# A change to a kernel

A Trainium2 kernel in Tile for eight cores. Each change is traced through the code before it is run; then its result is given, and at the end why.

## The inputs

From the reference program:

~~~python
D_MODEL = 1024
BATCH = 1
SEQ = 1024
DEPTH = 2
N_META = 16
BLOCK = 128
MLA_HEADS = 4
Q_LORA = 256
KV_LORA = 256
QK_NOPE = 128
QK_ROPE = 64
QK_HEAD = QK_NOPE + QK_ROPE
V_HEAD = 128
MLA_WIDTH = MLA_HEADS * V_HEAD
RET_HEADS = 4
RET_HEAD = 128
RET_WIDTH = RET_HEADS * RET_HEAD
MIX_WIDTH = MLA_WIDTH + RET_WIDTH
IN_SIZES = (Q_LORA, KV_LORA, QK_ROPE, RET_WIDTH, RET_WIDTH, RET_WIDTH, RET_WIDTH)
N_IN = sum(IN_SIZES)
D_FF = -(-(8 * D_MODEL) // (3 * 256)) * 256
ROPE_BASE = 10000.0
EPS = 1e-6
NEG_INF = -1e30
kernel_name = "hybrid_mla_retention_swiglu"
_drawn_inputs = setup_float32
def setup_float32(seed: int = 0) -> dict:
    key = jax.random.key(0)
    ks = jax.random.split(key, 20)
    def w(k, shape, fan_in):
        return jax.random.normal(k, shape, jnp.float32) * fan_in ** -0.5
    def gain(k, shape):
        return 1.0 + 0.02 * jax.random.normal(k, shape, jnp.float32)
    return {
        "x": jax.random.normal(ks[0], (BATCH, SEQ, D_MODEL), jnp.float32),
        "meta_tokens": jax.random.normal(ks[1], (N_META, D_MODEL), jnp.float32),
        "attn_norm_g": gain(ks[2], (DEPTH, D_MODEL)),
        "w_in": w(ks[3], (DEPTH, D_MODEL, N_IN), D_MODEL),
        "q_a_norm_g": gain(ks[4], (DEPTH, Q_LORA)),
        "w_q_b": w(ks[5], (DEPTH, Q_LORA, MLA_HEADS * QK_HEAD), Q_LORA),
        "kv_a_norm_g": gain(ks[6], (DEPTH, KV_LORA)),
        "w_kv_b": w(ks[7], (DEPTH, KV_LORA, MLA_HEADS * (QK_NOPE + V_HEAD)), KV_LORA),
        "q_norm_g": gain(ks[8], (DEPTH, QK_HEAD)),
        "k_norm_g": gain(ks[9], (DEPTH, QK_HEAD)),
        "mla_out_norm_g": gain(ks[10], (DEPTH, MLA_WIDTH)),
        "ret_norm_g": gain(ks[11], (DEPTH, RET_WIDTH)),
        "ret_norm_b": 0.02 * jax.random.normal(ks[12], (DEPTH, RET_WIDTH), jnp.float32),
        "w_out": w(ks[13], (DEPTH, MIX_WIDTH, D_MODEL), MIX_WIDTH),
        "ffn_norm_g": gain(ks[14], (DEPTH, D_MODEL)),
        "w_gate_up": w(ks[15], (DEPTH, D_MODEL, 2 * D_FF), D_MODEL),
        "w_down": w(ks[16], (DEPTH, D_FF, D_MODEL), D_FF),
    }
def setup_float32(seed=0):
    import zlib
    import numpy as np
    out = dict(_drawn_inputs(seed))
    spreads = {}
    factors = {'q_a_norm_g': 4.605,
     'q_norm_g': 4.995,
     'k_norm_g': 4.458,
     'mla_out_norm_g': 3.331,
     'ret_norm_g': 6.061,
     'ret_norm_b': 5.621,
     'ffn_norm_g': 3.393}
    for name, (base, spread) in spreads.items():
        noise = np.random.default_rng([zlib.crc32(name.encode()), seed]).standard_normal(out[name].shape)
        drawn = base * np.exp(spread * noise) if base else spread * noise
        out[name] = __import__('jax').numpy.asarray(drawn.astype(out[name].dtype))
    for name, factor in factors.items():
        out[name] = (out[name] * factor).astype(out[name].dtype)
    return out
def setup_inputs():
    return {k: jnp.asarray(v).astype(jnp.bfloat16) for k, v in setup_float32(0).items()}
~~~

## The kernel

This version passes the check below. Parts that the changes do not touch are left out, as marked.

~~~python
import ml_dtypes
import numpy as np
import concourse.bass as bass
import concourse.tile as tile
from concourse import mybir
F32 = mybir.dt.float32
BF = mybir.dt.bfloat16
FH = mybir.dt.float16
ACT = mybir.ActivationFunctionType
ALU = mybir.AluOpType
AX = mybir.AxisListType
ALL = ("core_a", "core_b", "hbm")
GROUPS = [list(range(8))]
T = 130
EPS = 1e-6
NEG = -1e30
def input_shard_spec():
    return {"x": (None, ALL, None), "meta_tokens": (ALL, None)}
def host_tables():
    gam = 1.0 - 2.0 ** (-5.0 - np.arange(4, dtype=np.float64))
    lg = np.log(gam)
    idx = np.arange(128, dtype=np.float64)
    ks = 128.0 ** -0.5
    t = {}
    rope = np.zeros((8, 128, 4, T), np.float32)
    mask = np.zeros((8, 128, 1024), np.float32)
    coef = np.zeros((8, 128, 40), np.float32)
    mmask = np.full((8, 128, 64), NEG, np.float32)
    mdec = np.zeros((8, 128, 64), np.float32)
# ... lines 30 to 32 left out
    for c in range(8):
# ... lines 34 to 36 left out
        rope[c, :, 0] = np.tile(np.cos(am).T, (4, 1))
        rope[c, :, 1] = np.tile(np.sin(am).T, (4, 1))
        rope[c, :, 2] = np.tile(np.cos(ar).T, (2, 1))
        rope[c, :, 3] = np.tile(np.sin(ar).T, (2, 1))
# ... lines 41 to 43 left out
        coef[c, :, 32:40] = np.exp((15 - 2 * c - np.arange(2))[None, :] * lg[:, None]).reshape(1, 8) * ks
        for i in range(8):
            if i < j:
                coef[c, :, i * 4:i * 4 + 4] = np.exp(128.0 * lg * (j - 1 - i))[None]
        for h in range(4):
            for i in range(2):
                n = 2 * c + i
                mmask[c, h * 32 + 2:h * 32 + 32] = 0.0
                for k in range(n + 1):
                    mmask[c, h * 32 + i, h * 16 + k] = 0.0
# ... lines 54 to 69 stand in the diff
            for i in range(D // 2):
                m[b * D + i, b * D + i + D // 2] = -1.0
                m[b * D + i + D // 2, b * D + i] = 1.0
        return m
    r64, r128 = rot(64, 2), rot(128, 1)
    dup = np.zeros((128, 128))
# ... lines 76 to 78 left out
    rdup = np.zeros((128, 128))
# ... lines 80 to 87 left out
def kernel(tc, ins, outs):
    nc = tc.nc
    V, S, G, P, SY = nc.vector, nc.scalar, nc.gpsimd, nc.tensor, nc.sync
    tabs = {k: nc.inline_tensor(np.ascontiguousarray(v), name="tab_" + k) for k, v in host_tables().items()}
# ... lines 92 to 94 left out
    with ExitStack() as st:
        cp = st.enter_context(tc.sbuf_pool(name="cst", bufs=1))
# ... lines 97 to 99 left out
        def mm(shape=(128, 512), dt=F32, n=None):
            return pp.tile(list(shape), dt, name="mm", tag="mm", bufs=8)
        SH = {"kh16": ("x16", 2), "rv16": ("x16", 2), "qh16": ("x16", 2), "rk_": ("rn", 1), "rqn": ("rn", 1), "sqn": ("sqn", 1),
              "sqn2": ("sqn", 1), "xt": ("b2k", 2), "mt": ("b2k", 2), "sq": ("b2k", 2), "om": ("b2k", 2), "hT": ("hg", 1), "identf": ("on", 2),
              "sS0": ("aa", 1), "sS1": ("hg", 1)}
        def act(name, shape, dt, bufs=1):
            tag, bufs = SH.get(name, (name, bufs))
            return ap_.tile(list(shape), dt, name=name, tag=tag, bufs=bufs)
        def bc(ap, shape):
            return ap.to_broadcast(list(shape))
        st.enter_context(tc.manual_schedule(engines={mybir.EngineType.PE, mybir.EngineType.Activation, mybir.EngineType.DVE, mybir.EngineType.SP}))
        ones = cp.tile([128, 768], BF, name="ones")
        S.dma_start(out=ones[:], in_=tabs["ones"][:, :])
# ... lines 113 to 119 left out
        def warm(n):
            pw = mm([128, 512])
            for i in range(n):
                P.matmul(pw[:], dum[:, 0:128], dum[:], start=True, stop=True)
# ... lines 124 to 126 left out
        S.dma_start(out=mt[:], in_=ins["meta_tokens"][:, :])
        S.preload_act_table_set("natural_log_exp_and_others")
        rope = cp.tile([128, 4, T], F32, name="rope")
        G.dma_start(out=rope[:].rearrange("p a t -> p (a t)"), in_=tabs["rope"][bass.ds(pid * 128, 128), :])
        ga2 = cp.tile([12, 256], BF, name="ga2")
        V.memset(ga2[:], 0.0)
        gb = cp.tile([40, 128], BF, name="gb")
        off = {"k_norm_g": 8, "q_norm_g": 10}
        S.dma_start(out=ga2[0:4, 0:128], in_=ins["kv_a_norm_g"].rearrange("l (k p) -> (l k) p", p=128))
# ... lines 136 to 148 stand in the diff
            off[n] = r
            r += k
        ident = mats[:, 0:128]
        r64T, r128T, dupT, rdupT = [mats[:, 128 * i:128 * i + 128] for i in range(1, 5)]
        o1024, o256, o1 = [ones[:, 128 * i:128 * i + 128] for i in range(3)]
        opar = [ones[:, 384 + 128 * i:512 + 128 * i] for i in range(2)]
# ... lines 155 to 162 stand in the diff
        V.memset(pmz2[:], 0.0)
        qmz = cp.tile([128, 3, 4, 32], FH, name="qmz")
        V.memset(qmz[:], 0.0)
        sz = cp.tile([128, 2, 128], FH, name="sz")
# ... lines 167 to 173 stand in the diff
            pg = mm([128, w_, n], BF)
            for i in range(w_):
                P.transpose(pg[:, i], g_[:, 128 * i:128 * i + 128], identb[0:n, 0:n])
            V.tensor_copy(out=gf[:], in_=pg[:])
            return gf[:].rearrange("p w n -> p (w n)")
        def diags(a, b):
            for i in range(a, b):
                V.tensor_scalar(diag[:, i, :], ident, pc[:, i:i + 1], None, op0=ALU.mult)
        h = cp.tile([128, 8, T], F32, name="h")
        warm(5)
# ... lines 184 to 189 left out
        V.tensor_copy(out=h[:, 0:4, 0:128], in_=pst[0][:])
        S.copy(h[:, 4:8, 0:128], pst[1][:])
        V.tensor_copy(out=h[:, :, 128:130], in_=psm[:])
        GN = gains("ga1", ga1, 16)
        def ring(name, shape, tag="ring", bufs=7):
            return wp.tile(list(shape), BF, name=name, tag=tag, bufs=bufs)
        queue = []
        def wdma(out, in_, after=None):
            d = SY.dma_start(out=out, in_=in_)
            queue.append(d)
            if after is not None:
                tc.add_manual_dep(d.ins, after.ins.name, mybir.DependencyInfo(mybir.DependencyClass.Sync, mybir.DependencyReason.DATA),
                                  reason="behind the exchange")
            if len(queue) > 3:
# ... lines 204 to 210 stand in the diff
            wkv = wp.tile([128, 2, 1024], BF, name="wkv", tag="wkv", bufs=1)
            wdma(wkv[:], ins["w_kv_b"][l].rearrange("(k p) n -> p k n", p=128))
            wdma(wa[:, :, 0:256], win[:, :, 0:256])
            wq = wp.tile([128, 2, 768], BF, name="wq", tag="wq", bufs=1)
# ... lines 215 to 223 stand in the diff
                        wdma(wq[:, k, 0:512].rearrange("p (h d) -> p h d", h=4), wqs[:, k, :, 0:128])
                        wdma(wq[:, k, 512:768].rearrange("p (h d) -> p h d", h=4), wqs[:, k, :, 128:192])
# ... lines 226 to 234 stand in the diff
            wg = ins["w_gate_up"][l].rearrange("(k p) n -> p k n", p=128)
            for i in range(11):
                t = ring("wg%d" % i, [128, 8, 512], *tags.get("g%d" % i, ("ring", 7)))
                wdma(t[:, :, 0:256], wg[:, :, 256 * i:256 * i + 256], after if i == 0 else None)
                wdma(t[:, :, 256:512], wg[:, :, 2816 + 256 * i:2816 + 256 * i + 256])
# ... lines 240 to 247 left out
        def powm(o, i, eps):
            S.activation(o, i, ACT.Ln, bias=epsc[:, 0:1] if eps == EPS else epsc[:, 1:2])
            S.activation(o, o, ACT.Exp, scale=-0.5)
        GRP = ((0, 3), (3, 3), (6, 2))
        class Norm:
# ... lines 253 to 264 left out
            def scale(self, a, n, eng):
                eng.tensor_tensor(self.hg[:, a:a + n, 0:self.TT], h[:, a:a + n, 0:self.TT],
                                bc(self.gain[:, a:a + n].unsqueeze(2), [128, n, self.TT]), op=ALU.mult)
            def finish(self):
                TT = self.TT
                warm(4)
                hn = act("hn", [128, 8, T], FH)
# ... lines 272 to 276 left out
                for k in (6, 7):
                    V.scalar_tensor_tensor(hn[:, k, 0:TT], h[:, k, 0:TT], self.gain[:, k:k + 1], rs[:, 0:TT], op0=ALU.mult, op1=ALU.mult)
                return hn
        def lin(ps, w, c0, n, src, t0, t1):
            for k in range(8):
                P.matmul(ps, w[:, k, c0:c0 + n], src[:, k, t0:t1], start=k == 0, stop=k == 7)
# ... lines 283 to 285 left out
        na.feed(4, 4)
        na.sums(0, 4)
# ... lines 288 to 294 stand in the diff
            hn = na.finish()
            KT = wp.tile([128, 2, 8, 3, T], FH, name="KT", tag="kt", bufs=1)
            VA = wp.tile([128, 8, 512], FH, name="VA", tag="vu", bufs=2)
            UA = wp.tile([128, 8, 528], FH, name="UA", tag="vu", bufs=2)
            if first:
                dg = iter(range(0, 32, 4))
            def diag_step():
                if first:
                    i = next(dg, None)
                    if i is not None:
                        diags(i, i + 4)
            ko, qo = off["k_norm_g"], off["q_norm_g"]
            go, bo = off["ret_norm_g"] + 4 * l, off["ret_norm_b"] + 4 * l
            def two(t, j, TT):
                if isinstance(t, list):
                    return t[j][:, :, 0:TT]
                return t[:, j, 0:2 * T].rearrange("p (a t) -> p a t", a=2)[:, :, 0:TT]
            def linear(w_, nm_, TT, js, pb):
                for j in js:
                    for i in range(2):
                        lin(two(pb, j, TT)[:, i], w_[nm_], 256 * j + 128 * i, 128, hn, 0, TT)
# ... lines 316 to 318 left out
            cqn = act("cqn", [128, 2, T], FH)
# ... lines 320 to 389 left out
            for j in range(2):
# ... lines 391 to 397 left out
                for p_ in range(2):
                    sl = slice(64 * p_, 64 * p_ + 64)
# ... lines 400 to 405 left out
            with tc.collective(replica_groups=GROUPS, shared_outs=[KT[:], VA[:], mallv[:]], sems=4, stream="kv") as cc:
                inc = []
                for j in range(2):
                    inc.append(cc.remote_dma_broadcast_einops(KT[:, j].rearrange("p r a t -> p r (a t)"),
                                                              ksend[:, j].rearrange("p a t -> p (a t)"),
                                                              remote_sem=cc.sems[j], repeat="R p f -> S p R f"))
                i3 = cc.remote_dma_broadcast_einops(mallv[0:16, :], mvsend[:], remote_sem=cc.sems[3], repeat="R p f -> S (R p) f")
                inc.append(cc.remote_dma_broadcast_einops(VA[:], vsend[:], remote_sem=cc.sems[2], repeat="R p f -> S p R f"))
                for j in range(2):
# ... lines 415 to 510 stand in the diff
            sgb = act("sgb", [128, 4, T], F32)
            srt = act("srt", [128, 4, 128], FH)
            def rq_lin(j):
                ps = mm([128, 2, T])
                for i in range(2):
                    lin(ps[:, i, 0:TQ], w["rq"], 256 * j + 128 * i, 128, hn, 0, TQ)
                V.tensor_copy(out=qh16[:, 2 * j:2 * j + 2, 0:TQ], in_=ps[:, :, 0:TQ])
            def rq_rot(j):
                pr = rot(qh16, j, TQ)
                t1 = act("t1", [128, 2, T], F32, bufs=2)
                t2 = act("t2", [128, 2, T], F32, bufs=2)
                V.tensor_tensor(t1[:, :, 0:TQ], qh16[:, 2 * j:2 * j + 2, 0:TQ], bc(rope[:, 2:3, 0:TQ], [128, 2, TQ]), op=ALU.mult)
                V.tensor_tensor(t2[:, :, 0:TQ], pr[:, :, 0:TQ], bc(rope[:, 3:4, 0:TQ], [128, 2, TQ]), op=ALU.mult)
                V.tensor_tensor(qh[:, 2 * j:2 * j + 2, 0:TQ], t1[:, :, 0:TQ], t2[:, :, 0:TQ], op=ALU.add)
                G.tensor_tensor(qx[:, 2 * j:2 * j + 2], qh[:, 2 * j:2 * j + 2, 0:128], xi.rearrange("p (h t) -> p h t", h=4)[:, 2 * j:2 * j + 2],
                                op=ALU.mult)
            def rg_lin(j):
                ps = mm([128, 2, T])
                for i in range(2):
                    lin(ps[:, i, 0:TQ], w["rg"], 256 * j + 128 * i, 128, hn, 0, TQ)
                V.tensor_scalar(sg[:, 2 * j:2 * j + 2, 0:TQ], ps[:, :, 0:TQ], -40.0, None, op0=ALU.max)
            def silu_gate(j):
                th = act("th", [128, 2, T], F32, bufs=2)
                sj = sg[:, 2 * j:2 * j + 2, 0:TQ]
                S.activation(th[:, :, 0:TQ], sj, ACT.Exp, scale=-1.0)
                S.activation(th[:, :, 0:TQ], th[:, :, 0:TQ], ACT.Ln, bias=1.0)
                S.activation(th[:, :, 0:TQ], th[:, :, 0:TQ], ACT.Exp, scale=-1.0)
                G.tensor_tensor(sj, th[:, :, 0:TQ], sj, op=ALU.mult)
                G.tensor_tensor(sgb[:, 2 * j:2 * j + 2, 0:TQ], sj, bc(GB[:, bo + 2 * j:bo + 2 * j + 2].unsqueeze(2), [128, 2, TQ]), op=ALU.mult)
                G.tensor_tensor(sj, sj, bc(GB[:, go + 2 * j:go + 2 * j + 2].unsqueeze(2), [128, 2, TQ]), op=ALU.mult)
# ... lines 541 to 545 left out
            sc = float(192.0 ** 0.5)
            mo = off["mla_out_norm_g"] + 4 * l
            mx = act("mx", [128, 4], F32)
            smm = act("smm", [128, 4, 16], F32)
            nb = act("nb", [128, 4], F32)
# ... lines 551 to 553 left out
            hd = {}
            def metascores():
                psm_ = mm([128, 4, 16])
                for hh in range(4):
                    P.matmul(psm_[:, hh, :], qn[:, hh, 0:128], KT[:, hh // 2, :, hh % 2, 128:130], start=True, stop=False)
                    P.matmul(psm_[:, hh, :], qrz[:, hh, 0:128], KT[:, hh // 2, :, 2, 128:130], start=False, stop=True)
                V.tensor_reduce(mx[:], psm_[:], axis=AX.X, op=ALU.max)
                S.copy(smm[:], psm_[:])
            def scores(hh):
                mh = act("mh", [128, 2], F32, bufs=2)
                sS = act("sS%d" % (hh % 2), [128, 1024], F32)
                for a in range(2):
                    pS = mm([128, 512])
# ... lines 567 to 574 stand in the diff
                S.activation(pr_[:], hd["S", hh][:], ACT.Exp, bias=nb[:, hh:hh + 1], scale=sc, accum_out=ssum[:, hh:hh + 1])
                S.activation(pmz2[:, hh % 2, 0:16], smm[:, hh, :], ACT.Exp, bias=nb[:, hh:hh + 1], scale=sc, accum_out=ssum[:, 4 + hh:5 + hh])
                s_ = ssum[:, hh:hh + 1]
                hd["P", hh] = pr_
            def turn(hh):
                pT = mm([128, 8, 128], FH)
                for i in range(8):
                    P.transpose(pT[:, i, :], hd["P", hh][:, 128 * i:128 * i + 128], ident)
                P.transpose(hd["X"][:, hh, :], pmz2[:, hh % 2, :], ident)
# ... lines 584 to 587 left out
                hd["T", hh] = (pt, ptm)
            def values(hh):
                pt, ptm = hd["T", hh]
                po = hd["O"][:, hh, :]
                P.matmul(po, ptm[:], mallv[:, 128 * hh:128 * hh + 128], start=True, stop=False)
                for i in range(8):
                    P.matmul(po, pt[:, i, :], VA[:, i, 128 * hh:128 * hh + 128], start=False, stop=i == 7)
            def rms_rows(po_, l2, ss, nm):
                junk = act("osq", [128, 128], BF, bufs=2)
# ... lines 597 to 614 stand in the diff
            def stack(src, nm, n=128):
                ps = mm([128, 128])
                for hh in range(4):
                    P.matmul(ps[:], reph[0:n, 128 * hh:128 * hh + 128], src[0:n, 128 * hh:128 * hh + 128], start=hh == 0, stop=hh == 3)
                b = act(nm, [128, 128], FH)
                V.tensor_copy(out=b[:], in_=ps[:])
                return b
            def gnorm(po_, nh, nm):
                st_ = act("gst", [128, 4, 6], F32, bufs=2)
# ... lines 624 to 629 left out
                def done():
# ... lines 631 to 639 left out
            def metatok():
                um = act("um", [128, 2, 4, 16], FH)
# ... lines 642 to 651 left out
            def metastate():
                kvm = hd["kvm"]
                pu0 = mm([128, 4, 128])
                for i in range(4):
                    P.matmul(pu0[:, i, :], kvm[:, i, :], kvm[:, 4 + i, :], start=True, stop=True)
                u0 = act("u0", [128, 4, 128], FH)
                S.copy(u0[:], pu0[:])
                return u0
            def state(u0):
# ... lines 661 to 665 left out
                sst = act("sst", [128, 4, 128], FH)
                S.copy(sst[:], pst_[:])
                return sst
            def cross(sst):
                por = mm([128, 4, 128])
                for i in range(4):
                    P.matmul(por[:, i, :], srt[:, i, :], rv[:, i, :], start=True, stop=False)
                    P.matmul(por[:, i, :], qx[:, i, :], sst[:, i, :], start=False, stop=True)
                return gnorm(por, 4, "orn")
            def yret(orn):
                prT = mm([128, 4, 128], FH)
                for i in range(4):
                    P.transpose(prT[:, i, :], orn[:, i, :], ident)
                tt = act("tt", [128, 4, 128], F32)
# ... lines 680 to 688 stand in the diff
                    P.matmul(pm_[:, hh, :], qm[1], KT[:, hh // 2, :, 2, 128:130], start=False, stop=True)
                smq = act("smq", [128, 64], F32)
                mq = act("mq", [128, 2], F32)
                V.tensor_tensor(smq[:], pm_[:].rearrange("p h k -> p (h k)"), mmask, op=ALU.add)
                V.tensor_reduce(mq[:, 0:1], smq[:], axis=AX.X, op=ALU.max)
                V.tensor_scalar(mq[:, 1:2], mq[:, 0:1], -sc, None, op0=ALU.mult)
# ... lines 695 to 728 stand in the diff
            def acc3():
                return [mm([128, 3, T]) for g in range(3)]
            pg3 = []
            def wout(ks, gs=(0, 1, 2)):
                if not pg3:
                    pg3.extend(acc3())
                for g in gs:
                    o0, n = GRP[g]
# ... lines 737 to 746 stand in the diff
                rq_rot(1)
                rg_lin(0)
                silu_gate(0)
            hd["X"] = mm([128, 8, 128], FH)
# ... lines 751 to 763 stand in the diff
            scores(2)
# ... lines 765 to 829 stand in the diff
                    nf.scale(o0, n, (G, V)[g])
            warm(3)
            for o0, n in GRP:
                nf.sums(o0, n)
# ... lines 834 to 875 left out
        V.tensor_copy(out=identf[:], in_=identb)
# ... lines 877 to 895 left out
        with tc.collective(replica_groups=GROUPS, shared_outs=evs, sems=4, stream="o") as cc:
            inc = [cc.remote_dma_broadcast_einops(evs[q], om[:, q, :], remote_sem=cc.sems[q], repeat="R p f -> S p R f") for q in range(4)]
            for q in range(4):
                cc.wait_inc(cc.sems[q], inc[q], acquire=[evs[q]])
        for q in range(4):
            SY.dma_start(out=out[0].rearrange("(r p) f -> p r f", p=128)[:, :, 256 * q:256 * q + 256], in_=evs[q])
~~~

## The check

Each version is built for the chip and then run in the instruction-level simulator with its race detector on. The run must end, and the outputs must be finite and agree with the reference within bounds. A version can fail by a data race, a semaphore race, a deadlock, NaN or inf, wrong values, a read of memory that it has not written, or a refusal by the build. The simulator fills memory that was never written with NaN and refuses most reads of bytes that still belong to an earlier tile. Tile gives a tile its slot at its first write; tiles of one tag take their slots in the order in which the code first writes them, while other ready work may be reordered; a deadlock over slots is found when the kernel is built.

## Change 1, to the kernel above

~~~diff
--- before.py
+++ after.py
@@ -54,16 +54,16 @@
                     mdec[c, h * 32 + i, h * 16 + k] = np.exp((n - 15) * lg[h])
     t["rope"] = rope.reshape(8 * 128, 4 * T)
     t["mask"] = mask.reshape(8 * 128, 1024).astype(ml_dtypes.bfloat16)
-    t["percore"] = np.concatenate([coef, mmask, mdec], 2).reshape(8 * 128, 168)
+    zeta = np.stack([np.exp((127 - idx) * lg[h]) * ks for h in range(4)], 1)
+    t["percore"] = np.concatenate([coef, mmask, mdec, np.broadcast_to(zeta[None], (8, 128, 4)).astype(np.float32)], 2).reshape(8 * 128, 172)
     d = idx[None, :] - idx[:, None]
     dec = np.stack([np.where(d >= 0, np.exp(np.maximum(d, 0) * lg[h]), 0.0) * ks for h in range(4)], 1)
     xi = np.broadcast_to(np.stack([np.exp((idx + 1) * lg[h]) for h in range(4)])[None], (128, 4, 128))
-    zeta = np.stack([np.exp((127 - idx) * lg[h]) * ks for h in range(4)], 1)
     reph = np.zeros((128, 4, 128))
     for h in range(4):
         for k in range(16):
             reph[k, h, h * 16 + k] = 1.0
-    t["cst"] = np.concatenate([a.reshape(128, -1) for a in (dec, xi, zeta, reph)], 1).astype(np.float16)
+    t["cst"] = np.concatenate([a.reshape(128, -1) for a in (dec, xi, reph)], 1).astype(np.float16)
     def rot(D, n):
         m = np.zeros((128, 128))
         for b in range(n):
@@ -136,13 +136,13 @@
         SY.dma_start(out=ga2[8:10, 0:192], in_=ins["k_norm_g"][:, :])
         mats = cp.tile([128, 640], FH, name="mats")
         S.dma_start(out=mats[:], in_=tabs["mats"][:, :])
-        pc = cp.tile([128, 168], F32, name="pc")
+        pc = cp.tile([128, 172], F32, name="pc")
         G.dma_start(out=pc[:], in_=tabs["percore"][bass.ds(pid * 128, 128), :])
         mask = cp.tile([128, 1024], BF, name="mask")
         G.dma_start(out=mask[:], in_=tabs["mask"][bass.ds(pid * 128, 128), :])
         S.dma_start(out=ga2[4:8, 0:128], in_=ins["q_a_norm_g"].rearrange("l (k p) -> (l k) p", p=128))
         S.dma_start(out=ga2[10:12, 0:192], in_=ins["q_norm_g"][:, :])
-        cst = cp.tile([128, 1540], FH, name="cst")
+        cst = cp.tile([128, 1536], FH, name="cst")
         r = 0
         for n, k in (("mla_out_norm_g", 8), ("ret_norm_g", 8), ("ret_norm_b", 8), ("ffn_norm_g", 16)):
             G.dma_start(out=gb[r:r + k, :], in_=ins[n].rearrange("l (k p) -> (l k) p", p=128))
@@ -155,8 +155,8 @@
         identb = ones[:, 640:768]
         dec = cst[:, 0:512]
         xi = cst[:, 512:1024]
-        reph = cst[:, 1028:1540]
-        mzeta, mmask, mdec = pc[:, 32:40], pc[:, 40:104], pc[:, 104:168]
+        reph = cst[:, 1024:1536]
+        mzeta, mmask, mdec, zeta = pc[:, 32:40], pc[:, 40:104], pc[:, 104:168], pc[:, 168:172]
         qrz = cp.tile([128, 4, T], FH, name="qrz")
         V.memset(qrz[:], 0.0)
         pmz2 = cp.tile([128, 2, 128], FH, name="pmz2")
@@ -167,7 +167,6 @@
         V.memset(sz[:], 0.0)
         mallv = cp.tile([128, 512], FH, name="mallv")
         G.memset(mallv[:], 0.0)
-        zeta = cp.tile([128, 4], F32, name="zeta")
         diag = cp.tile([128, 32, 128], FH, name="diag")
         def gains(nm, g_, n, w_=1):
             gf = cp.tile([128, w_, n], F32, name=nm + "f")
@@ -204,7 +203,7 @@
                 tc.add_manual_dep(d.ins, queue[-4].ins.name, mybir.DependencyInfo(mybir.DependencyClass.Sync, mybir.DependencyReason.DATA),
                                   reason="bounded queue")
         def wload(l):
-            w = {}
+            w = {"late": []}
             win = ins["w_in"][l].rearrange("(k p) n -> p k n", p=128)
             wa = wp.tile([128, 8, 576], BF, name="wa", tag="wa", bufs=1)
             wdma(wa[:, :, 256:576], win[:, :, 256:576])
@@ -215,9 +214,16 @@
             w["a"], w["kv"], w["q"] = wa, wkv, wq
             for i, nm in ((1, "rk"), (2, "rv"), (0, "rq"), (3, "rg")):
                 t = ring("w" + nm, [128, 8, 512])
-                for k in (0, 4):
+                w[nm] = t
+                def rload(k, t=t, i=i):
                     wdma(t[:, k:k + 4], win[:, k:k + 4, 576 + 512 * i:1088 + 512 * i])
-                w[nm] = t
+                if l == 0 and nm != "rk":
+                    w["late"] += [lambda f=rload: f(0), lambda f=rload: f(4)]
+                    if nm == "rv":
+                        w["late"].append(lambda: wdma(cst[:], tabs["cst"][:, :]))
+                else:
+                    rload(0)
+                    rload(4)
                 if nm == "rk":
                     wqs = ins["w_q_b"][l].rearrange("(k p) (h d) -> p k h d", p=128, h=4)
                     for k in range(2):
@@ -226,9 +232,14 @@
             wo = ins["w_out"][l].rearrange("(k p) n -> p k n", p=128)
             for i in range(2):
                 t = ring("wo%d" % i, [128, 4, 1024])
+                w["o%d" % i] = t
+                kk = 4 * i if l == 0 else 4 - 4 * i
                 for k in (0, 2):
-                    wdma(t[:, k:k + 2], wo[:, 4 - 4 * i + k:6 - 4 * i + k, :])
-                w["o%d" % i] = t
+                    f = lambda t=t, k=k, kk=kk: wdma(t[:, k:k + 2], wo[:, kk + k:kk + k + 2, :])
+                    if l == 0:
+                        w["late"].append(f)
+                    else:
+                        f()
             return w
         def fload(l, w, after):
             tags = {"g5": ("kt", 1), "g6": ("vu", 2), "g7": ("vu", 2), "d4": ("kt", 1)}
@@ -288,7 +299,6 @@
         na.sums(4, 4)
         na.scale(0, 3, V)
         na.scale(3, 3, V)
-        S.dma_start(out=cst[:], in_=tabs["cst"][:, :])
         for l in range(2):
             first = l == 0
             TQ = T if first else 128
@@ -415,96 +425,97 @@
                     cc.wait_inc(cc.sems[j], inc[j], acquire=[KT[:, j]])
                 cc.wait_inc(cc.sems[3], i3, acquire=[mallv[:]])
                 cc.wait_inc(cc.sems[2], inc[2], acquire=[VA[:]])
+            for f in w["late"]:
+                f()
             pqr = mm([128, 2, T])
-            for j in range(2):
-                for k in range(2):
-                    P.matmul(pqr[:, j, 0:TQ], w["q"][:, k, 512 + 128 * j:640 + 128 * j], cqn[:, k, 0:TQ], start=k == 0, stop=k == 1)
-            S.activation(sqr[:, :, 0:TQ], pqr[:, :, 0:TQ], ACT.Square)
-            pq = [mm([128, 2, T]), mm([128, 2, T])]
-            for j in range(2):
-                for i in range(2):
-                    hh = 2 * j + i
+            pq = [None, None]
+            def q_lin():
+                for j in range(2):
                     for k in range(2):
-                        P.matmul(two(pq, j, TQ)[:, i], w["q"][:, k, hh * 128:hh * 128 + 128], cqn[:, k, 0:TQ], start=k == 0, stop=k == 1)
-                S.activation(sqn2[:, 2 * j:2 * j + 2, 0:TQ], two(pq, j, TQ), ACT.Square)
-            prk.append(mm([128, 2, T]))
-            linear(w, "rk", T, (0, 1) if first else (1,), prk)
-            diag_step()
-            diag_step()
-            for j in range(2):
+                        P.matmul(pqr[:, j, 0:TQ], w["q"][:, k, 512 + 128 * j:640 + 128 * j], cqn[:, k, 0:TQ], start=k == 0, stop=k == 1)
+                S.activation(sqr[:, :, 0:TQ], pqr[:, :, 0:TQ], ACT.Square)
+                for j in range(2):
+                    pq[j] = mm([128, 2, T])
+                    for i in range(2):
+                        hh = 2 * j + i
+                        for k in range(2):
+                            P.matmul(two(pq, j, TQ)[:, i], w["q"][:, k, hh * 128:hh * 128 + 128], cqn[:, k, 0:TQ], start=k == 0, stop=k == 1)
+                    S.activation(sqn2[:, 2 * j:2 * j + 2, 0:TQ], two(pq, j, TQ), ACT.Square)
+            def q_sum():
+                for j in range(2):
+                    psq = mm([128, 2, T])
+                    for i in range(2):
+                        P.matmul(psq[:, i, 0:TQ], o1, sqn2[:, 2 * j + i, 0:TQ], start=True, stop=False)
+                        P.matmul(psq[:, i, 0:TQ], opar[i], sqr[:, j, 0:TQ], start=False, stop=True)
+                    powm(rqn[:, 2 * j:2 * j + 2, 0:TQ], psq[:, :, 0:TQ], 192 * EPS)
+            def q_norm():
+                for j in range(2):
+                    V.scalar_tensor_tensor(qn[:, 2 * j:2 * j + 2, 0:TQ], two(pq, j, TQ), GA[:, qo + l:qo + l + 1],
+                                           rqn[:, 2 * j:2 * j + 2, 0:TQ], op0=ALU.mult, op1=ALU.mult)
+                for p_ in range(2):
+                    sl = slice(64 * p_, 64 * p_ + 64)
+                    V.scalar_tensor_tensor(qr16[sl, :, 0:TQ], pqr[sl, :, 0:TQ], GA[sl, 12 + qo + l:13 + qo + l], rqn[sl, p_::2, 0:TQ],
+                                           op0=ALU.mult, op1=ALU.mult)
+            def q_rope():
+                prt = mm([128, 2, T])
+                for j in range(2):
+                    P.matmul(prt[:, j, 0:TQ], r64T, qr16[:, j, 0:TQ], start=True, stop=True)
+                t1 = act("t1", [128, 2, T], F32, bufs=2)
+                t2 = act("t2", [128, 2, T], F32, bufs=2)
+                V.tensor_tensor(t1[:, :, 0:TQ], qr16[:, :, 0:TQ], bc(rope[:, 0:1, 0:TQ], [128, 2, TQ]), op=ALU.mult)
+                V.tensor_tensor(t2[:, :, 0:TQ], prt[:, :, 0:TQ], bc(rope[:, 1:2, 0:TQ], [128, 2, TQ]), op=ALU.mult)
+                for p_ in range(2):
+                    sl = slice(64 * p_, 64 * p_ + 64)
+                    V.tensor_tensor(qrz[sl, p_::2, 0:TQ], t1[sl, :, 0:TQ], t2[sl, :, 0:TQ], op=ALU.add)
+            def rk_lin(j):
+                if j or first:
+                    while len(prk) <= j:
+                        prk.append(mm([128, 2, T]))
+                    linear(w, "rk", T, (j,), prk)
+            def rk_copy(j):
                 S.copy(kh16[:, 2 * j:2 * j + 2, :], two(prk, j, T))
             def rot(src, j, TT):
                 pr = mm([128, 2, T])
                 for i in range(2):
                     P.matmul(pr[:, i, 0:TT], r128T, src[:, 2 * j + i, 0:TT], start=True, stop=True)
                 return pr
-            def rope_out(o, ps, pr, j, TT, eng):
+            def rk_rope(j):
+                pr = rot(kh16, j, T)
                 t1 = act("t1", [128, 2, T], F32, bufs=2)
                 t2 = act("t2", [128, 2, T], F32, bufs=2)
-                V.tensor_tensor(t1[:, :, 0:TT], ps, bc(rope[:, 2:3, 0:TT], [128, 2, TT]), op=ALU.mult)
-                V.tensor_tensor(t2[:, :, 0:TT], pr[:, :, 0:TT], bc(rope[:, 3:4, 0:TT], [128, 2, TT]), op=ALU.mult)
-                eng.tensor_tensor(o[:, 2 * j:2 * j + 2, 0:TT], t1[:, :, 0:TT], t2[:, :, 0:TT], op=ALU.add)
-            prv = [mm([128, 2, T]), mm([128, 2, T])]
-            for j in range(2):
-                pr = rot(kh16, j, T)
-                rope_out(kh, two(prk, j, T), pr, j, T, V)
-            for j in range(2):
-                psq = mm([128, 2, T])
+                V.tensor_tensor(t1[:], two(prk, j, T), bc(rope[:, 2:3, :], [128, 2, T]), op=ALU.mult)
+                V.tensor_tensor(t2[:], pr[:], bc(rope[:, 3:4, :], [128, 2, T]), op=ALU.mult)
+                V.tensor_tensor(kh[:, 2 * j:2 * j + 2, :], t1[:], t2[:], op=ALU.add)
+            def rv_lin(j):
+                pv_ = mm([128, 2, T])
                 for i in range(2):
-                    P.matmul(psq[:, i, 0:TQ], o1, sqn2[:, 2 * j + i, 0:TQ], start=True, stop=False)
-                    P.matmul(psq[:, i, 0:TQ], opar[i], sqr[:, j, 0:TQ], start=False, stop=True)
-                powm(rqn[:, 2 * j:2 * j + 2, 0:TQ], psq[:, :, 0:TQ], 192 * EPS)
-            linear(w, "rv", T, (0,), prv)
-            S.copy(rv16[:, 0:2, :], two(prv, 0, T))
-            for j in range(2):
-                V.scalar_tensor_tensor(qn[:, 2 * j:2 * j + 2, 0:TQ], two(pq, j, TQ), GA[:, qo + l:qo + l + 1],
-                                       rqn[:, 2 * j:2 * j + 2, 0:TQ], op0=ALU.mult, op1=ALU.mult)
-            for p_ in range(2):
-                sl = slice(64 * p_, 64 * p_ + 64)
-                V.scalar_tensor_tensor(qr16[sl, :, 0:TQ], pqr[sl, :, 0:TQ], GA[sl, 12 + qo + l:13 + qo + l], rqn[sl, p_::2, 0:TQ],
-                                       op0=ALU.mult, op1=ALU.mult)
-            linear(w, "rv", T, (1,), prv)
-            S.copy(rv16[:, 2:4, :], two(prv, 1, T))
-            diag_step()
-            diag_step()
+                    lin(pv_[:, i], w["rv"], 256 * j + 128 * i, 128, hn, 0, T)
+                S.copy(rv16[:, 2 * j:2 * j + 2, :], pv_[:])
             usend = act("usend", [128, 528], FH)
-            G.tensor_tensor(usend[:, 512:520].rearrange("p (h t) -> p h t", h=4), kh[:, :, 128:130],
-                            mzeta.rearrange("p (h t) -> p h t", h=4), op=ALU.mult)
-            G.tensor_copy(out=usend[:, 520:528].rearrange("p (h t) -> p h t", h=4), in_=rv16[:, :, 128:130])
             kz = act("kz", [128, 4, 128], FH)
             rv = act("rv", [128, 4, 128], FH)
-            pkt = mm([128, 4, 128], FH)
-            for i in range(4):
-                P.transpose(pkt[:, i, :], kh[:, i, 0:128], ident)
-            if first:
-                V.tensor_copy(out=zeta[:], in_=cst[:, 1024:1028])
-            V.tensor_tensor(kz[:], pkt[:], bc(zeta[:, 0:4].unsqueeze(2), [128, 4, 128]), op=ALU.mult)
-            pv2 = mm([128, 4, 128], FH)
-            for i in range(4):
-                P.transpose(pv2[:, i, :], rv16[:, i, 0:128], ident)
-            S.copy(rv[:], pv2[:])
-            pu = mm([128, 4, 128])
-            for i in range(4):
-                P.matmul(pu[:, i, :], kz[:, i, :], rv[:, i, :], start=True, stop=True)
-            ucp = S.copy(usend[:, 0:512], pu[:].rearrange("p a f -> p (a f)"))
-            with tc.collective(replica_groups=GROUPS, shared_outs=[UA[:]], sems=1, stream="u") as cc:
-                i2 = cc.remote_dma_broadcast_einops(UA[:], usend[:], remote_sem=cc.sems[0], repeat="R p f -> S p R f")
-                cc.wait_inc(cc.sems[0], i2, acquire=[UA[:]])
-            fload(l, w, ucp)
-            diag_step()
-            prt = mm([128, 2, T])
-            for j in range(2):
-                P.matmul(prt[:, j, 0:TQ], r64T, qr16[:, j, 0:TQ], start=True, stop=True)
-            t1 = act("t1", [128, 2, T], F32, bufs=2)
-            t2 = act("t2", [128, 2, T], F32, bufs=2)
-            V.tensor_tensor(t1[:, :, 0:TQ], qr16[:, :, 0:TQ], bc(rope[:, 0:1, 0:TQ], [128, 2, TQ]), op=ALU.mult)
-            V.tensor_tensor(t2[:, :, 0:TQ], prt[:, :, 0:TQ], bc(rope[:, 1:2, 0:TQ], [128, 2, TQ]), op=ALU.mult)
-            for p_ in range(2):
-                sl = slice(64 * p_, 64 * p_ + 64)
-                V.tensor_tensor(qrz[sl, p_::2, 0:TQ], t1[sl, :, 0:TQ], t2[sl, :, 0:TQ], op=ALU.add)
-            diag_step()
-            if first:
-                GB = gains("gb", gb, 40)
+            def u_k():
+                pkt = mm([128, 4, 128], FH)
+                for i in range(4):
+                    P.transpose(pkt[:, i, :], kh[:, i, 0:128], ident)
+                V.tensor_tensor(kz[:], pkt[:], bc(zeta.unsqueeze(2), [128, 4, 128]), op=ALU.mult)
+            def u_v():
+                pv2 = mm([128, 4, 128], FH)
+                for i in range(4):
+                    P.transpose(pv2[:, i, :], rv16[:, i, 0:128], ident)
+                S.copy(rv[:], pv2[:])
+                G.tensor_tensor(usend[:, 512:520].rearrange("p (h t) -> p h t", h=4), kh[:, :, 128:130],
+                                mzeta.rearrange("p (h t) -> p h t", h=4), op=ALU.mult)
+                G.tensor_copy(out=usend[:, 520:528].rearrange("p (h t) -> p h t", h=4), in_=rv16[:, :, 128:130])
+            def u_send():
+                pu = mm([128, 4, 128])
+                for i in range(4):
+                    P.matmul(pu[:, i, :], kz[:, i, :], rv[:, i, :], start=True, stop=True)
+                ucp = S.copy(usend[:, 0:512], pu[:].rearrange("p a f -> p (a f)"))
+                with tc.collective(replica_groups=GROUPS, shared_outs=[UA[:]], sems=1, stream="u") as cc:
+                    i2 = cc.remote_dma_broadcast_einops(UA[:], usend[:], remote_sem=cc.sems[0], repeat="R p f -> S p R f")
+                    cc.wait_inc(cc.sems[0], i2, acquire=[UA[:]])
+                fload(l, w, ucp)
             qh16 = act("qh16", [128, 4, T], FH)
             qx = act("qx", [128, 4, 128], FH)
             sg = act("sg", [128, 4, T], F32)
@@ -567,8 +578,8 @@
                     P.matmul(pS[:], qn[:, hh, 0:128], KT[:, hh // 2, 4 * a:4 * a + 4, hh % 2, 0:128], start=True, stop=False)
                     P.matmul(pS[:], qrz[:, hh, 0:128], KT[:, hh // 2, 4 * a:4 * a + 4, 2, 0:128], start=False, stop=True)
                     V.tensor_tensor_reduce(out=sS[:, 512 * a:512 * a + 512], in0=pS[:], in1=mask[:, 512 * a:512 * a + 512], scale=1.0,
-                                           scalar=mh[:, 0:1] if a else mx[:, hh:hh + 1], op0=ALU.add, op1=ALU.max, accum_out=mh[:, a:a + 1])
-                V.tensor_scalar(nb[:, hh:hh + 1], mh[:, 1:2], -sc, None, op0=ALU.mult)
+                                           scalar=mx[:, hh:hh + 1], op0=ALU.add, op1=ALU.max, accum_out=mh[:, a:a + 1])
+                V.tensor_scalar(nb[:, hh:hh + 1], mh[:, 1:2], mh[:, 0:1], -sc, op0=ALU.max, op1=ALU.mult)
                 hd["S", hh] = sS
             def probs(hh):
                 pr_ = act("pr_", [128, 1024], FH, bufs=2)
@@ -597,18 +608,14 @@
                 S.activation(junk[:], po_, ACT.Square, scale=128.0 ** -0.5, accum_out=ss)
                 S.activation(ss, ss, ACT.Ln, bias=l2)
                 S.activation(ss, ss, ACT.Exp, scale=-0.5)
-                def done():
-                    o = act(nm, [128, 128], FH, bufs=2)
-                    V.tensor_scalar(o[:], po_, ss, None, op0=ALU.mult)
-                    return o
-                return done
+                o = act(nm, [128, 128], FH, bufs=2)
+                S.activation(o[:], po_, ACT.Copy, scale=ss)
+                return o
             def on_a(hh):
                 s_ = ssum[:, hh:hh + 1]
                 V.tensor_tensor(s_, s_, ssum[:, 4 + hh:5 + hh], op=ALU.add)
                 V.tensor_scalar(oss[:, 4 + hh:5 + hh], s_, s_, EPS, op0=ALU.mult, op1=ALU.mult)
                 hd["N", hh] = rms_rows(hd["O"][:, hh, :], oss[:, 4 + hh:5 + hh], oss[:, hh:hh + 1], "on")
-            def on_b(hh):
-                hd["N", hh] = hd["N", hh]()
             def yout(hh):
                 P.transpose(hd["X"][:, 4 + hh, :], hd["N", hh][:], ident)
                 S.activation(y[:, hh, 0:128], hd["X"][:, 4 + hh, :], ACT.Copy, scale=GB[:, mo + hh:mo + hh + 1])
@@ -680,9 +687,9 @@
                 V.tensor_tensor(tt[:], prT[:], sg[:, :, 0:128], op=ALU.mult)
                 V.tensor_tensor(y[:, 4:8, 0:128], tt[:], sgb[:, :, 0:128], op=ALU.add)
             def mq_scores():
-                for i, src in enumerate((qn, qrz, qh)):
+                for i, src in enumerate((qn, qrz)):
                     G.tensor_copy(out=qmz[:, i, :, 0:2], in_=src[:, :, 128:130])
-                qm = [qmz[:, i].rearrange("p h i -> p (h i)") for i in range(3)]
+                qm = [qmz[:, i].rearrange("p h i -> p (h i)") for i in range(2)]
                 pm_ = mm([128, 4, 16])
                 for hh in range(4):
                     P.matmul(pm_[:, hh, :], qm[0], KT[:, hh // 2, :, hh % 2, 128:130], start=True, stop=False)
@@ -695,34 +702,39 @@
                 sume = act("sume", [128, 3], F32)
                 S.activation(sz[:, 0, 0:64], smq[:], ACT.Exp, bias=mq[:, 1:2], scale=sc, accum_out=sume[:, 0:1])
                 V.tensor_scalar(sume[:, 1:2], sume[:, 0:1], sume[:, 0:1], EPS, op0=ALU.mult, op1=ALU.mult)
-                hd["vst"] = stack(mallv, "vst")
-                return qm, sume
-            def mq_ret(qm):
-                hd["rst"] = stack(hd["kvm"][:, 4:8].rearrange("p a f -> p (a f)"), "rst", 16)
+                hd["sume"] = sume
+            def mq_mla():
+                vst = stack(mallv, "vst")
+                pzt = mm([128, 128], FH)
+                P.transpose(pzt[:], sz[:, 0, :], ident)
+                szt = act("szt", [128, 128], FH, bufs=2)
+                V.tensor_copy(out=szt[:], in_=pzt[:])
+                pom = mm([128, 128])
+                P.matmul(pom[:], szt[:], vst[:], start=True, stop=True)
+                sume = hd["sume"]
+                hd["onm"] = rms_rows(pom[:], sume[:, 1:2], sume[:, 2:3], "onm")
+            def mq_mla_y():
+                pmT = mm([128, 128], FH)
+                P.transpose(pmT[:], hd["onm"][:], ident)
+                v0 = pmT[:].rearrange("p (h i) -> p h i", h=4)
+                V.tensor_tensor(y[:, 0:4, 128:130], v0[:, :, 0:2], bc(GB[:, mo:mo + 4].unsqueeze(2), [128, 4, 2]), op=ALU.mult)
+            def mq_ret():
+                G.tensor_copy(out=qmz[:, 2, :, 0:2], in_=qh[:, :, 128:130])
                 prm = mm([128, 64])
-                P.matmul(prm[:], qm[2], hd["um"][:, 0].rearrange("p h k -> p (h k)"), start=True, stop=True)
+                P.matmul(prm[:], qmz[:, 2].rearrange("p h i -> p (h i)"), hd["um"][:, 0].rearrange("p h k -> p (h k)"), start=True, stop=True)
                 V.tensor_tensor(sz[:, 1, 0:64], prm[:], mdec, op=ALU.mult)
-            def mq_out():
-                pzt = mm([128, 2, 128], FH)
-                for i in range(2):
-                    P.transpose(pzt[:, i, :], sz[:, i, :], ident)
-                szt = act("szt", [128, 2, 128], FH)
+                rst = stack(hd["kvm"][:, 4:8].rearrange("p a f -> p (a f)"), "rst", 16)
+                pzt = mm([128, 128], FH)
+                P.transpose(pzt[:], sz[:, 1, :], ident)
+                szt = act("szt", [128, 128], FH, bufs=2)
                 V.tensor_copy(out=szt[:], in_=pzt[:])
-                pom = mm([128, 2, 128])
-                P.matmul(pom[:, 0, :], szt[:, 0, :], hd["vst"][:], start=True, stop=True)
-                P.matmul(pom[:, 1, :], szt[:, 1, :], hd["rst"][:], start=True, stop=True)
-                return pom
-            def mq_norm(pom, sume):
-                onm = rms_rows(pom[:, 0, :], sume[:, 1:2], sume[:, 2:3], "onm")
-                orm = gnorm(pom[:, 1:2, :], 1, "orm")
-                return onm, orm
-            def mq_y(onm, orm):
-                pmT = mm([128, 2, 128], FH)
-                P.transpose(pmT[:, 0, :], onm[:], ident)
-                P.transpose(pmT[:, 1, :], orm[:, 0, :], ident)
-                v0 = pmT[:, 0, :].rearrange("p (h i) -> p h i", h=4)
-                v1 = pmT[:, 1, :].rearrange("p (h i) -> p h i", h=4)
-                V.tensor_tensor(y[:, 0:4, 128:130], v0[:, :, 0:2], bc(GB[:, mo:mo + 4].unsqueeze(2), [128, 4, 2]), op=ALU.mult)
+                pom = mm([128, 1, 128])
+                P.matmul(pom[:, 0, :], szt[:], rst[:], start=True, stop=True)
+                return gnorm(pom, 1, "orm")
+            def mq_ret_y(orm):
+                pmT = mm([128, 128], FH)
+                P.transpose(pmT[:], orm[:, 0, :], ident)
+                v1 = pmT[:].rearrange("p (h i) -> p h i", h=4)
                 tm = act("tm", [128, 4, 2], F32)
                 V.tensor_tensor(tm[:], v1[:, :, 0:2], sg[:, :, 128:130], op=ALU.mult)
                 V.tensor_tensor(y[:, 4:8, 128:130], tm[:], sgb[:, :, 128:130], op=ALU.add)
@@ -737,10 +749,36 @@
                     for k in ks:
                         for i in range(n):
                             oc = o0 + i
-                            wt = w["o0"][:, k - 4] if k >= 4 else w["o1"][:, k]
+                            wt = w["o%d" % ((k // 4) ^ (0 if first else 1))][:, k % 4]
                             P.matmul(pg3[g][:, i, 0:TQ], wt[:, 128 * oc:128 * oc + 128], y[:, k, 0:TQ], start=k == 0 and i == 0,
-                                     stop=k == 3 and i == n - 1)
-            if not first:
+                                     stop=k == (7 if first else 3) and i == n - 1)
+            if first:
+                GB = gains("gb", gb, 40)
+                q_lin()
+                diag_step()
+                diag_step()
+                q_sum()
+                q_norm()
+                diag_step()
+                q_rope()
+                diag_step()
+                diag_step()
+                warm(6)
+            else:
+                q_lin()
+                rk_lin(1)
+                for j in range(2):
+                    rk_copy(j)
+                for j in range(2):
+                    rk_rope(j)
+                q_sum()
+                rv_lin(0)
+                q_norm()
+                rv_lin(1)
+                u_k()
+                u_v()
+                u_send()
+                q_rope()
                 rq_lin(0)
                 rq_lin(1)
                 rq_rot(0)
@@ -751,13 +789,11 @@
             hd["O"] = mm([128, 4, 128])
             metascores()
             scores(0)
-            if first:
-                rq_lin(0)
             scores(1)
             probs(0)
             if first:
-                rq_lin(1)
-                rq_rot(0)
+                diag_step()
+                warm(2)
             else:
                 rg_lin(1)
                 inner()
@@ -765,65 +801,86 @@
             probs(1)
             turn(0)
             if first:
-                rq_rot(1)
+                rk_lin(0)
+                rk_lin(1)
+                mq_scores()
+                rk_copy(0)
+                rk_copy(1)
             scores(3)
+            if first:
+                rk_rope(0)
             values(0)
             probs(2)
             on_a(0)
             turn(1)
             if first:
-                rg_lin(0)
-                qm, sume = mq_scores()
-                silu_gate(0)
+                rk_rope(1)
+                rv_lin(0)
+                rv_lin(1)
             else:
                 silu_gate(1)
-            on_b(0)
+            turn(2)
+            values(1)
             probs(3)
-            values(1)
             on_a(1)
-            turn(2)
-            metatok()
-            on_b(1)
             if first:
+                u_k()
+                u_v()
+                mq_mla()
+                u_send()
+                rq_lin(0)
+                rq_lin(1)
+                turn(3)
+                values(2)
+                on_a(2)
+                rq_rot(0)
+                rq_rot(1)
+                yout(0)
+                yout(1)
+                values(3)
+                on_a(3)
+                mq_mla_y()
+                rg_lin(0)
                 rg_lin(1)
+                yout(2)
                 inner()
-            yout(0)
-            values(2)
-            u0 = metastate()
-            on_a(2)
-            turn(3)
-            if first:
-                mq_ret(qm)
+                silu_gate(0)
                 silu_gate(1)
-            yout(1)
-            sst = state(u0)
-            on_b(2)
-            values(3)
-            on_a(3)
-            gn = cross(sst)
-            if first:
-                pom = mq_out()
-                onm, orm = mq_norm(pom, sume)
+                yout(3)
+                wout((0, 1))
+                metatok()
+                u0 = metastate()
+                wout((2, 3))
+                sst = state(u0)
+                gn = cross(sst)
+                gm = mq_ret()
+                orn = gn()
+                orm = gm()
+                yret(orn)
+                mq_ret_y(orm)
             else:
+                metatok()
+                yout(0)
+                turn(3)
+                u0 = metastate()
+                values(2)
+                on_a(2)
+                yout(1)
+                sst = state(u0)
+                values(3)
+                on_a(3)
+                gn = cross(sst)
                 yout(2)
                 wout((0, 1))
-            on_b(3)
-            orn = gn()
-            if first:
-                yout(2)
-                onm, orm = onm(), orm()
-            else:
+                orn = gn()
                 wout((2,))
-            yret(orn)
-            if first:
-                mq_y(onm, orm)
-                wout((0, 1, 2))
-            wout((4, 5, 6, 7))
-            yout(3)
+                yret(orn)
+                wout((4, 5, 6, 7))
+                yout(3)
             nf = Norm(GB[:, off["ffn_norm_g"] + 8 * l:off["ffn_norm_g"] + 8 * l + 8], TQ)
             warm(2)
             for g, (o0, n) in enumerate(GRP):
-                wout((3,), (g,))
+                wout((4, 5, 6, 7) if first else (3,), (g,))
                 V.tensor_tensor(h[:, o0:o0 + n, 0:TQ], h[:, o0:o0 + n, 0:TQ], pg3[g][:, 0:n, 0:TQ], op=ALU.add)
                 nf.feed(o0, n)
                 if g < 2:
~~~

### Trace

1. The hunks in order.
 - Tables: `zeta` moves from `cst` (1540 to 1536 columns, fp16) to `percore` (168 to 172, fp32).
 - Tiles: `pc` widens, `cst` shrinks, `reph` starts at 1024, the `zeta` tile goes.
 - `wload`: layer 0 defers the rv, rq, rg, `wo` and `cst` loads into `w["late"]`; `wo` halves swap for layer 0.
 - The ACT-queue `cst` load goes; `late` runs after the kv collective.
 - The q, rk, rv and u blocks become functions.
 - `scores`: both halves seed with `mx`, and `nb` is combined later.
 - `rms_rows` writes its output at once on ACT.
 - The meta-query code splits into mla and ret parts.
 - `wout` indexing and `stop` change; the first layer gets a new order, and layer 1 is rearranged.

2. Tables. `coef` 40 + `mmask` 64 + `mdec` 64 + 4 = 172. `zeta` is (128,4), and `zeta[None]` broadcasts to (8,128,4). `idx`, `lg` and `ks` exist before that line. `dec`, `xi`, `reph` give 512 each, so 1536, and `reph = cst[:, 1024:1536]`. Columns 168:172 of `pc` are filled by the existing percore DMA. `bc(zeta.unsqueeze(2), [128, 4, 128])` is a broadcast fp32 SBUF operand beside PSUM `pkt`: one PSUM input, legal. Space changes by a few bytes.

3. Do the lambdas bind the right loop values? `rload(k, t=t, i=i)`, `lambda f=rload`, and `lambda t=t, k=k, kk=kk` freeze theirs; `l`, `win`, `wo` belong to that one call. `w["late"]` is empty for layer 1, whose loads run at once.

4. Who reads `cst` before its late load? The printed readers are `xi` in `rq_rot` and `reph` in `stack`; `inner` lies partly unseen. All are called after the late loop, so the write is traced before those reads.

5. Ring order, 7 slots. Layer 0 first writes: wrk, wrv, wrq, wrg, wo0, wo1, then wg0 as seventh. wg1 takes wrk's slot (`rk_lin`, already before `u_send`), wg2 wrv's, wg3 wrq's, wg4 wrg's; wg8 and wg9 take wo0 and wo1. SP stalls there until `rq_lin`, `rg_lin` and `wout` run on PE. Does PE need anything behind those stalls? Those matmuls read weights loaded by `late`, ahead of `fload` on SP. g5 waits on KT, g6 and g7 on VA and UA, all freed by PE work that needs no later SP load. No cycle.

6. `wo` indexing. Layer 0: `kk = 4 * i`, so o0 holds k 0 to 3; `(k // 4) ^ 0` picks o0 for k=2, slice 2. Layer 1: `kk = 4 - 4 * i`, o0 holds 4 to 7; k=5 gives 1^1=0, slice 1. Right. Flags: layer 0 order is 0,1,2,3,4..7, start at k=0,i=0, stop at k=7; layer 1 still ends at k=3. Each `pg3` tile has its own bank, so no other `first_mm` clears its bits; the Trainium skill's PSUM page limits the clearing to that bank, and the other columns find cleared bits and overwrite.

7. `scores`: each half computes max(mx, half); `tensor_scalar(nb, mh1, mh0, -sc, max, mult)` uses one pointer scalar and one immediate. Same value as the chained form.

8. `rms_rows`: `S.activation(o, po_, Copy, scale=ss)` has a per-partition scale, a legal ACT form, reading PSUM and writing SBUF fp16. But `on` has 2 slots. In the first layer `on_a(2)` is written before `yout(0)`. Can that lock? ACT holds at on#2 until PE runs `yout(0)`'s transpose of on#0. Before it on PE stand `values(2)` and the matmuls of the two `rq_rot` calls. These need `qh16`, copied by V in `rq_lin`, and two mm slots freed by V or by ACT work ahead of `on_a(2)`. V's own ops in `on_a(2)` and `rq_rot` need nothing from the stalled ACT copy. `yout(0)` writes X, whose earlier printed readers precede the stall. PE therefore reaches `yout(0)`, and ACT resumes. `values(3)`, which writes O against ACT's read in `on_a(2)`, comes after `yout(0)` on PE. on#3 needs on#1, freed by `yout(1)`, already ahead of it. Layer 1 has `yout(0)` before `on_a(2)` and `yout(1)` before `on_a(3)`.

9. `turn(2)` now precedes `values(1)`; the buffer count of `pt` is left out. Even with one slot, the evacuation of turn 2 would wait for PE's `values(1)`, which needs `pt(1)` and its `ptm`, `mallv`, `VA` and O, whose reader `on_a(0)` is earlier. PE does not wait on that evacuation first. `probs(2)` follows `turn(0)` and `probs(3)` follows `turn(1)`, so the two halves of `pmz2` and the two `pr_` slots are free.

10. PSUM, 8 slots, first layer. From `turn(0)`: pT, X, prk0, prk1, pm_, two pS, pr make eight. O at `values(0)` takes pT0's slot, whose readers precede. `rk_rope(1)` frees prk1. ACT before the rot: the `mq_scores` exp waits on V, V waits on PE's `pm_`, all earlier in order. At `wout((0, 1))` X and O are past `yout(3)` and `on_a(3)`; `pg3` 3 + por + pom + a transient is 6. Layer 1: pqr, pq0, pq1, prk0, prk1, pr, pr, psq0 are eight; psq1 waits for V's `rk_rope(0)`, which depends only on earlier copies. X + `pg3` + por + prT is 6 at the tail.

11. Tags with shared slots. x16 writes go kh16, rv16, qh16; qh16 takes kh16's slot after `rk_rope`. sS0 and sS1 are rewritten after `probs(0)` and `probs(1)`. `szt` is 256 B twice against 512 B once.

12. New reads against writers. `mq_scores` follows `q_norm` and `q_rope`. `hd["sume"]` precedes `mq_mla`. `qmz[:, 2]` is copied in `mq_ret`, after `rq_rot`. `hd["um"]` and `hd["kvm"]` come from `metatok`, called earlier. `GB` is made first in the first branch. Columns 128:130 of `y` 0 to 3 come from `mq_mla_y`, before `wout((0, 1))`; those of 4 to 7 from `mq_ret_y`, before the last `wout`. `usend` is filled in all 528 columns before the send. `diag_step` is called 5+1=6 times where it was called 2+2+1+1=6, before `state`.

13. `rk_lin`: `while len(prk) <= j` covers either start length; the creation of `prk` is left out, but layer 1 used slot 0 without computing it here before too, and `if j or first` keeps that.

14. Weighing. No printed line yields a fault. The riskiest new access is the ACT write of on#2 ahead of `yout(0)`, closed by `P.transpose(hd["X"][:, 4 + hh, :], hd["N", hh][:], ident)` being reachable on PE with no later ACT work. What remains is the left-out bodies of `metatok`, `inner` and `turn`. The forecast is a pass.

Verdict before the run: it passes the check (chance of passing: 82 in 100).

### Result

The version passed the check.

## Why change 1 passed

A near version read memory that it had not written, or went out of bounds:

~~~text
concourse.bass_interp.WorkerFailure: Worker process crashed during simulation: 1 (exit code 1), 2 (exit code 1), 7 (exit code 1), 8 (exit code 1)
Worker 1 raised RuntimeError: Attempt to read data for sbuf tensor diag_154 (id: 24) accessed memory that's uninitialized
(The other workers' errors are in this exception's `raised`, and on stderr.)
~~~

From that version to this one:

~~~diff
--- before.py
+++ after.py
@@ -763,4 +763,5 @@
                 q_rope()
                 diag_step()
+                diag_step()
                 warm(6)
             else:
~~~

The easiest thing to lose was a `diag_step()` call. `diag` is a [128, 32, 128] tile, written in the printed lines only in groups of four by `diags(i, i + 4)`, one group per call while `iter(range(0, 32, 4))` lasts: eight groups. Nothing in `diag_step` checks that all eight groups are taken, so a missing call is silent there.

The old block called it 2 + 2 + 1 + 1 = 6 times. This version also calls it six times: five in the `if first:` block and one beside `warm(2)`. Eight groups then need two more from elsewhere, which the printed lines do not show.

The near version lacks one of the two consecutive `diag_step()` calls after `q_rope()`, so five printed calls remain and, since the iterator counts up, the last group is never written. Its message fits: "tensor diag_154 ... accessed memory that's uninitialized". The reader of `diag` is in left-out lines, likely `state`. The second `diag_step()` before `warm(6)` keeps the count. The rule comes from the code's count and the message; the chip was not run.

The trace in hindsight. The forecast was right. Step 12 decided it: "called 5+1=6 times where it was called 2+2+1+1=6", a correct count, and the count the near version breaks. The printed order does put all six calls before `state`, but that `state` is the reader rests on left-out lines, as do the reading of `metatok` for `hd["um"]` and `hd["kvm"]` in step 12 and the creation of `prk` in step 13. Step 14 named the write of the third `on` tile as the riskiest access, while the near version failed at `diag`. The pass settles, for the simulator only, the doubts about the left-out bodies of `metatok`, `inner` and `turn`. The ring, PSUM and `wout` numbers recount.

To carry over. When a change moves calls that each fill one group of a tile from an iterator, count the calls before and after against the number of groups, and check that all of them precede the first reader.
